# A change to a kernel

A Trainium2 kernel in raw Bass. Each change is traced through the code before it is run; then its result is given, and at the end why.

## The inputs

From the reference program:

~~~python
D_MODEL = 1024
BATCH = 1
SEQ = 1024
DEPTH = 1
DEC_BATCH = 8
DEC_SEQ = 4
PAST_LEN = 4096
PAGE_SIZE = 128
A_HEADS = 8
A_KDIM = 128
A_VDIM = D_MODEL // A_HEADS
A_KW = A_HEADS * A_KDIM
A_VW = A_HEADS * A_VDIM
A_CHUNK = 64
B_QHEADS = 16
B_KVHEADS = 2
B_HDIM = 64
B_GROUP = B_QHEADS // B_KVHEADS
B_QW = B_QHEADS * B_HDIM
B_KVW = B_KVHEADS * B_HDIM
WINDOW = 128
EPS = 1e-6
NEG = -1e30
SPLITS = (A_KW, A_KW, A_VW, A_VW, B_QW, B_KVW, B_KVW, B_QW, D_MODEL, D_MODEL)
IN_COLS = A_KW + A_KW + A_VW + A_VW + B_QW + B_KVW + B_KVW + B_QW + D_MODEL + D_MODEL
kernel_name = "hgrn2_swa_sink_gated_hybrid_step"
_drawn_inputs = setup_inputs
def setup_inputs(seed: int = 0) -> dict:
    key = jax.random.key(seed)
    ks = jax.random.split(key, 16)
    L = min(WINDOW, PAST_LEN)
    f32 = jnp.float32
    return {
        "x_prompt": jax.random.normal(ks[0], (BATCH, SEQ, D_MODEL), f32),
        "x_sample": jax.random.normal(ks[1], (DEC_BATCH, DEC_SEQ, D_MODEL), f32),
        "state_hgrn": 0.5 * jax.random.normal(ks[2], (DEPTH, DEC_BATCH, A_HEADS, A_KDIM, A_VDIM), f32),
        "cache_k": jax.random.normal(ks[3], (DEPTH, DEC_BATCH, L, B_KVHEADS, B_HDIM), f32),
        "cache_v": jax.random.normal(ks[4], (DEPTH, DEC_BATCH, L, B_KVHEADS, B_HDIM), f32),
        "norm_in": 1.0 + 0.02 * jax.random.normal(ks[5], (DEPTH, D_MODEL), f32),
        "w_in": jax.random.normal(ks[6], (DEPTH, D_MODEL, IN_COLS), f32) * D_MODEL ** -0.5,
        "lb_logits": 0.5 * jax.random.normal(ks[7], (DEPTH + 1, A_KW), f32),
        "a_gnorm": 1.0 + 0.02 * jax.random.normal(ks[8], (DEPTH, A_VDIM), f32),
        "b_sinks": 0.5 * jax.random.normal(ks[9], (DEPTH, B_QHEADS), f32),
        "w_pa": jax.random.normal(ks[10], (DEPTH, A_VW, D_MODEL), f32) * A_VW ** -0.5,
        "w_pb": jax.random.normal(ks[11], (DEPTH, B_QW, D_MODEL), f32) * B_QW ** -0.5,
        "w_out": jax.random.normal(ks[12], (DEPTH, D_MODEL, D_MODEL), f32) * D_MODEL ** -0.5,
        "norm_final": 1.0 + 0.02 * jax.random.normal(ks[13], (D_MODEL,), f32),
    }
def setup_inputs(seed=0):
    import zlib
    import numpy as np
    out = dict(_drawn_inputs(seed))
    spreads = {}
    factors = {'a_gnorm': 22.662, 'b_sinks': 200.0, 'norm_final': 20.54, 'w_pb': 4.859}
    for name, (base, spread) in spreads.items():
        noise = np.random.default_rng([zlib.crc32(name.encode()), seed]).standard_normal(out[name].shape)
        drawn = base * np.exp(spread * noise) if base else spread * noise
        out[name] = __import__('jax').numpy.asarray(drawn.astype(out[name].dtype))
    for name, factor in factors.items():
        out[name] = (out[name] * factor).astype(out[name].dtype)
    return out
~~~

## The kernel

This version passes the check below. Parts that the changes do not touch are left out, as marked.

~~~python
from contextlib import ExitStack
import concourse.bass as bass
from concourse import mybir
F32 = mybir.dt.float32
F32R = mybir.dt.float32r
I32 = mybir.dt.int32
ALU = mybir.AluOpType
ACT = mybir.ActivationFunctionType
P = 128
D = 1024
KT = D // P
SEQ = 1024
NB, DEC = 8, 4
NS = NB * DEC
T = SEQ + NS
NC = SEQ // P
SLOTS = 3
W = T // SLOTS
HEADS = 8
QH, HD = 16, 64
# ... lines 21 to 24 left out
OFF = dict(q=0, f=1024, i=2048, z=3072, qb=4096, kb=5120, vb=5248, zb=5376, ga=6400, gb=7424)
class Steps:
    def __init__(self, order):
        self.base, self.names, self.now, total = {}, {}, {}, 0
# ... lines 29 to 32 left out
    def at(self, where, step):
        phase, i = where
        return i * len(self.names[phase]) + (self.base[phase] + self.names[phase].index(step) + 1)
    def tick(self, where, step):
        phase = where[0]
        want = self.names[phase][self.now[phase] % len(self.names[phase])]
        assert want == step, f"{phase}: {step} stands where {want} is due"
        self.now[phase] += 1
        return 1
class Blocks:
    def __init__(self, first, per, i):
        self.first, self.per, self.i = first, per, i
    def __call__(self, k):
        return (self.i * self.per + (self.first + k), (self.first + k) % 2,
                self.i * (self.per // 2) + (self.first + k) // 2)
def hybrid_step(nc, x_prompt, x_sample, state_hgrn, cache_k, cache_v, norm_in, w_in, lb_logits, a_gnorm,
                b_sinks, w_pa, w_pb, w_out, norm_final, c_ident, c_causal, c_causal_s, c_batch,
                c_dist, c_slopes, c_bias_s,
                y_prompt, y_sample, st_prompt, ck_prompt, cv_prompt, st_sample, ck_sample, cv_sample):
    per_tile = lambda first, second: [f"{s}{t - d}" for t in range(NC + 2) for d, names in ((0, first), (1, second))
                                      for s in names if 0 <= t - d <= NC]
    next_head = lambda s: [s + "0", s + "1", s + "2"]
# ... lines 55 to 58 left out
    exps = [x for k in quarters for x in [f"es0_{k}", f"es1_{k}"] + units("p", k)]
# ... lines 60 to 63 left out
    exponentials = ["v0", "ebl", "ebs", "xkD", "v1", "x64", "x32", "v2", "xdq", "xdk", "xqI"]
    turned = ["vt0", "vt1", "vts"]
    act = Steps([
        ("pro", ["lb0", "lb1"] + per_tile(["ss", "ln", "rstd"], ["hi_a", "hi_b"]) + next_head("sf") + ["lnf"] + next_head("sigq") + next_head("sigz"), 1, 0),
        ("head", norms + exponentials + turned + next_head("sf")
         + ["lnf", "sigq0", "sq0", "sq1", "sqs", "sigq1", "sigq2"] + next_head("sigz"), HEADS - 1, len(norms)),
        ("last", norms + exponentials + turned + [f"k{g}{h}" for g in range(SLOTS) for h in "ab"] + ["sq0", "sq1", "sqs", "fl0", "fl1", "fls", "fx"] + next_head("sg"), 1, 0),
# ... lines 71 to 79 stand in the diff
        ("out", [f"{s}{t}" for t in range(NC + 1) for s in ("ss", "ln", "rs")], 1, 0),
    ])
    exponents = ["kf", "scan", "kDa", "kDs", "a64q", "a64k", "a32q", "a32k", "cs", "css", "xa", "xas", "xc"]
# ... lines 83 to 90 stand in the diff
        ("split_a", tiles8("l"), 1, 0),
        ("pa", next_head("m"), HEADS, 0),
        ("kv", ["sel0", "sel1", "vt1"] + next_head("z"), 1, 0),
        ("swa", softmax
         + [f"pt{n}" for n in range(1, NC, 2)] + ["h0", "h1"] + next_head("z"), HEADS - 1, 0),
        ("swa_l", softmax
         + [f"pt{n}" for n in range(1, NC, 2)] + ["h0", "h1"], 1, 0),
        ("swa_s", ["ct1"] + [f"t{u}" for u in range(4)] + ["nm0_0", "nm1_0", "dn0", "rd0"] + [f"n{u}" for u in range(4)] + ["pn", "h"], 1, 0),
# ... lines 99 to 103 left out
    pe = Steps([
        ("pro", ["par"] + [f"{s}{t}" for t in range(NC + 1) for s in ("xa", "xb")], 1, 0),
        ("head", ["vt0", "vt1", "vts", "kt0", "kt1", "kts", "p0", "p1", "ps", "u0", "u1",
                  "o0", "o1", "os", "us0", "us1", "ms0", "ms1", "mss"], HEADS - 1, 0),
        ("last", ["vt0", "vt1", "vts", "kt0", "kt1", "kts", "p0", "p1", "ps", "u0", "u1",
                  "o0", "o1", "os", "us0", "us1", "ms0", "ms1", "mss"], 1, 0),
        ("kv", ["vt0", "vt1", "vts", "kt"], 1, 0),
        ("swa", tiles8("s") + turn_order, HEADS - 1, 0),
        ("swa_l", tiles8("s") + turn_order, 1, 0),
        ("swa_s", ["ct0", "ct1", "s0", "s1", "s2", "s3", "pt", "pn", "o"], 1, 0),
        ("out", out_order, 1, 0),
    ])
    pool = Steps([
        ("pro", ["eps"], 1, 0),
        ("head", ["vexp", "s0e"], HEADS - 1, 0),
        ("last", ["vexp", "s0e"], 1, 0),
    ])
    ctx = ExitStack()
    with ctx:
# ... lines 123 to 127 left out
        ps_a, ps_b, ps_c, ps_d, ps_e = [ctx.enter_context(nc.psum_tensor(f"ps_{n}", [P, 512], F32)) for n in "abcde"]
# ... lines 129 to 133 left out
        kT = sb("kT", [P, 2, T])
        ident = sb("ident", [P, P])
        mean_m = sb("mean_m", [P, P])
        par = sb("par", [P, 32])
        lb = sb("lb", [P, HEADS])
        oml = sb("oml", [P, HEADS])
        noml = sb("noml", [P, HEADS])
# ... lines 141 to 171 left out
        S = sb("S", [P, NC, P], where=area)
        s0 = sb("s0", [P, NB, P], where=area)
        v_exp = sb("v_exp", [P, NB, P], where=area)
        E = sb("E", [P, NC + NB], where=area)
        cs = sb("cs", [P, 32 + NB], where=area)
        reset = sb("reset", [P, T], mybir.dt.bfloat16, where=area)
        causal = sb("causal", [P, P], I32, where=area)
        causal_s = sb("causal_s", [NS, NS], I32, where=area)
        batch_m = sb("batch_m", [NS, NB], where=area)
# ... lines 181 to 188 left out
        swa = ExitStack()
        zb = sb("zb", [P, T], where=swa)
        k_out = sb("k_out", [P, 2, P], where=swa)
        dist = sb("dist", [P, 2 * P], where=swa)
        bias = sb("bias", [P, 2, 2 * P], where=swa)
        sb("gate_pad", [P, T - 8 * P], where=swa)
        v_tk = sb("v_tk", [P, NC + 1, P], where=swa)
        qT = sb("qT", [P, T], where=swa)
        PT = sb("PT", [P, 3, 4, P], where=swa)
        q_s = sb("q_s", [P, NB, HEADS, DEC], where=swa)
        z_s = sb("z_s", [P, HEADS, NS], where=swa)
        stat = sb("stat", [P, 5, 2 * NC], where=swa)
        sinks = sb("sinks", [P, QH], where=swa)
        pick = sb("pick", [P, HEADS], where=swa)
        sink_m = sb("sink_m", [P, 2], where=swa)
        sinks_s = sb("sinks_s", [P, 2], where=swa)
        slopes = sb("slopes", [P, QH], where=swa)
        stat_s = sb("stat_s", [P, 5, 4], where=swa)
# ... lines 207 to 209 left out
        ck = sb("ck", [P, NB, P], where=sc)
        cv = sb("cv", [P, NB, P], where=sc)
        ckT = sb("ckT", [P, NB, P], where=sc)
        sc_s = sb("sc_s", [P, 4, P + NS], where=sc)
        sc.close()
        swa.close()
# ... lines 216 to 218 left out
        bias_s = qT[:, 0:4 * (P + NS)].rearrange("p (u k) -> p u k", u=4)
# ... lines 220 to 237 left out
        act_done, dve_done, pe_done, pool_done = sem("act_done"), sem("dve_done"), sem("pe_done"), sem("pool_done")
        w_loaded = [sem("w_loaded0"), sem("w_loaded1")]
        w_hi_ready, w_lo_ready, slot_done = sem("w_hi_ready"), sem("w_lo_ready"), sem("slot_done")
# ... lines 241 to 243 left out
        slopes_loaded, caches_loaded, bias_s_loaded = sem("slopes_loaded"), sem("caches_loaded"), sem("bias_s_loaded")
        caches_stored, wo_loaded, wo_hi_ready, wo_lo_ready = sem("caches_stored"), sem("wo_loaded"), sem("wo_hi_ready"), sem("wo_lo_ready")
# ... lines 246 to 249 left out
        w_pb_v = w_pb[0].rearrange("(s k d) c -> s d k c", s=2, d=HD)
        w_out_v = w_out[0].rearrange("(k p) c -> p k c", p=P)
        GA, KV, QZ, GB, PB = 33, 49, 50, 66, 74
        bank_of = lambda t, n: (pj + [ps_a, ps_b, ps_c, ps_d, ps_e])[(2 * t + n) % 8]
        score_bank = lambda n, h: ((ps_a, ps_b, ps_c, ps_d)[n % 4], h * 2 * P)
        pair_of = lambda m: ("swa_l", 0) if is_last(m) else ("swa", m)
# ... lines 256 to 259 left out
        span = lambda g: slice(g * W, (g + 1) * W)
        chunks = lambda a: a.rearrange("p (c t) -> p c t", c=NC)
        half = lambda g: slice(g * 512, (g + 1) * 512)
        by_head = lambda a, k: a.rearrange("p (k n h) -> p k h n", h=2, n=QU // 2)[:, k, :, :]
        now_of = lambda i: ("last", 0) if is_last(i) else ("head", i)
        prev_of = lambda i: ("pro", 0) if is_first(i) else ("head", i - 1)
        is_first = lambda i: isinstance(i, int) and i == 0
        is_last = lambda i: isinstance(i, int) and i == HEADS - 1
# ... lines 268 to 272 left out
        def _(sp):
            def load(B, src, col):
                n, p, _ = B
                if not (isinstance(n, int) and n < 2):
# ... lines 277 to 283 left out
            pro = Blocks(0, 1, 0)
# ... lines 285 to 288 left out
            sp.dma_start(g_row[:], norm_in.to_broadcast([P, D])).then_inc(g_loaded, 16)
            load_tokens(1)
            load(pro(0), w_in_v, OFF["f"])
            for t in range(2, NC + 1):
                load_tokens(t)
            load(pro(1), w_in_v, OFF["q"])
            load(pro(2), w_in_v, OFF["z"])
            sp.wait_ge(pe_done, pe.at(("pro", 0), f"xb{NC}"))
# ... lines 297 to 322 left out
            with nc.sync.Fori(1, HEADS - 1) as i:
                head(i)
            head(HEADS - 1)
            with nc.sync.Fori(1, HEADS - 1) as j:
                B = Blocks(GA, 2, j)
                load(B(1), w_pa_v, j * P)
# ... lines 329 to 339 stand in the diff
                for r in range(2):
                    sp.dma_start(w_raw[p][:, :, r * HD:(r + 1) * HD],
                                 w_in_v[:, :, bass.ds(m * HD + (off + r * QH // 2 * HD), HD)]).then_inc(w_loaded[p], 16)
# ... lines 343 to 348 stand in the diff
            sp.wait_ge(act_done, act.at(("kv", 0), "ks"))
            sp.wait_ge(dve_done, dve.at(("kv", 0), "vt1"))
            sp.dma_start(ck_prompt[0, 0].rearrange("t h d -> t (h d)"), k_out[:, 0, :]).then_inc(caches_stored, 16)
            sp.dma_start(cv_prompt[0, 0].rearrange("t h d -> t (h d)"), v_tk[:, NC - 1, :]).then_inc(caches_stored, 16)
            for m in range(NB):
                rows_m = slice(DEC * m, DEC * (m + 1))
                sp.dma_start(ck_sample[0, m, P - DEC:P].rearrange("t h d -> t (h d)"), k_out[rows_m, 1, :]).then_inc(caches_stored, 16)
                sp.dma_start(cv_sample[0, m, P - DEC:P].rearrange("t h d -> t (h d)"), v_tk[rows_m, NC, :]).then_inc(caches_stored, 16)
# ... lines 357 to 360 left out
            gb = Blocks(GB, 2, 0)
            load(gb(0), w_in_v, OFF["gb"])
            load(gb(1), w_in_v, OFF["gb"] + P)
            sp.wait_ge(pe_done, pe.at(("swa_l", 0), "t7"))
            sp.wait_ge(dve_done, dve.at(("swa_l", 0), "n15"))
# ... lines 366 to 368 left out
            def load_pb(B, col):
                n, p, _ = B
                sp.wait_ge(w_lo_ready, n - 1)
                for r in range(2):
                    sp.dma_start(w_raw[p][r * HD:(r + 1) * HD, :, :], w_pb_v[r, :, :, bass.ds(col, P)]).then_inc(w_loaded[p], 16)
            with nc.sync.Fori(0, 3) as j:
                B = Blocks(GB, 2, j)
                load(B(2), w_in_v, j * (2 * P) + (OFF["gb"] + 2 * P))
                load(B(3), w_in_v, j * (2 * P) + (OFF["gb"] + 3 * P))
# ... lines 378 to 381 left out
            def load_wo(n):
                if n == 0:
                    sp.wait_ge(dve_done, dve.at(("swa_s", 0), "h"))
# ... lines 385 to 395 left out
            sp.dma_start(g_fin[:], norm_final.rearrange("(o d) -> o d", o=1).to_broadcast([P, D])).then_inc(g_fin_loaded, 16)
# ... lines 397 to 411 left out
            sp.wait_ge(caches_stored, 16 * (4 + 2 * NB))
        @block.gpsimd
        def _(g):
# ... lines 415 to 418 left out
            pro = Blocks(0, 1, 0)
            g.memset(eps[:], EPS).then_inc(pool_done, pool.tick(("pro", 0), "eps"))
            for n in range(3):
                split_lo(pro(n))
            def head(i):
# ... lines 424 to 429 left out
                g.tensor_tensor(v_exp[0:NS], v_tok[0:NS, NC:NC + 1, :].to_broadcast([NS, NB, P]),
                                batch_m[:].rearrange("p (b o) -> p b o", o=1).to_broadcast([NS, NB, P]),
# ... lines 432 to 434 left out
                g.tensor_tensor(s0[:], s0[:], E[:, NC:NC + NB].rearrange("p (b o) -> p b o", o=1).to_broadcast([P, NB, P]),
# ... lines 436 to 453 left out
            with nc.gpsimd.Fori(0, 4) as j:
                B = Blocks(GB, 2, j)
# ... lines 456 to 470 left out
        def _(a):
            pr = ("pro", 0)
            nc.scalar.preload_act_table_set("natural_log_exp_and_others")
            def split_hi(B):
                n, p, h = B
                a.wait_ge(w_loaded[p], h * 32 + 32)
                if not (isinstance(n, int) and n < 2):
                    a.wait_ge(slot_done, n * 3 - 3)
                a.activation(w_h[p][:], w_raw[p][:], ACT.Copy).then_inc(w_hi_ready, 1)
            a.wait_ge(dve_done, dve.at(pr, "lbd1"))
# ... lines 481 to 483 left out
            pro = Blocks(0, 1, 0)
# ... lines 485 to 503 left out
            def sig(where, name, n_slot, g, out):
                a.wait_ge(slot_done, n_slot)
                a.activation(out[:, span(g)], pj[g][:, 0:W], ACT.Sigmoid).then_inc(act_done, act.tick(where, f"{name}{g}"))
            def copy(where, name, n_slot, g, out, scale=1.0):
                a.wait_ge(slot_done, n_slot)
                a.activation(out[:, span(g)], pj[g][:, 0:W], ACT.Copy, scale=scale).then_inc(act_done, act.tick(where, f"{name}{g}"))
            def log_f(where, i):
                nc.scalar.preload_act_table_set("natural_log_exp_and_others")
                a.wait_ge(act_done, act.at(where, "sf2"))
                a.activation(b[:], k[:], ACT.Ln, scale=oml[:, bass.ds(i, 1)], bias=lb[:, bass.ds(i, 1)]).then_inc(act_done, act.tick(where, "lnf"))
                nc.scalar.preload_act_table(ACT.Sigmoid)
            for n, (name, out) in enumerate((("sf", k), ("sigq", q), ("sigz", zs))):
# ... lines 516 to 519 left out
                if n + 2 < 4:
                    split_hi(pro(n + 2) if n == 0 else head_blocks(0)(0))
            def head(i):
                B, now = head_blocks(i), now_of(i)
                prev = prev_of(i)
                last = is_last(i)
                if not is_first(i):
                    nc.scalar.preload_act_table_set("natural_log_exp_and_others")
                    a.wait_ge(pe_done, pe.at(prev, "mss"))
# ... lines 529 to 533 left out
                if is_first(i):
                    nc.scalar.preload_act_table_set("natural_log_exp_and_others")
                split_hi(B(1))
                def v_copy(g):
                    a.wait_ge(slot_done, B(0)[0] * 3 + (g + 1))
                    a.activation(vT[:, span(g)], pj[g][:, 0:W], ACT.Copy).then_inc(act_done, act.tick(now, f"v{g}"))
                def exp(name, need, out, src, scale=1.0):
                    a.wait_ge(dve_done, dve.at(prev, need))
                    a.activation(out, src, ACT.Exp, scale=scale).then_inc(act_done, act.tick(now, name))
                v_copy(0)
                if not is_first(i):
                    a.wait_ge(pool_done, pool.at(prev, "s0e"))
                exp("ebl", "scan", E[:, 0:NC], chunks(b[:, 0:SEQ])[:, :, P - 1])
                exp("ebs", "scan", E[:, NC:NC + NB], b[:, SEQ:T].rearrange("p (b t) -> p b t", b=NB)[:, :, DEC - 1])
# ... lines 548 to 552 left out
                split_hi(B(2))
# ... lines 554 to 558 left out
                for n, (bank, cols) in enumerate(((ps_a, slice(0, 4)), (ps_b, slice(4, 8)))):
# ... lines 560 to 570 left out
                if last:
                    for g in range(SLOTS):
                        a.wait_ge(slot_done, B(1)[0] * 3 + (g + 1))
                        for h in range(2):
                            rows_h = slice(h * HD, (h + 1) * HD)
                            a.activation(kT[rows_h, h, span(g)], pj[g][rows_h, 0:W], ACT.Copy).then_inc(act_done, act.tick(now, f"k{g}{'ab'[h]}"))
                    split_hi(B(3))
# ... lines 578 to 584 left out
                    nc.scalar.preload_act_table(ACT.Sigmoid)
# ... lines 586 to 588 left out
                    split_hi(B(4))
                    return
                nc.scalar.preload_act_table(ACT.Sigmoid)
# ... lines 592 to 595 left out
                split_hi(B(3))
# ... lines 597 to 600 left out
                split_hi(B(4))
                a.wait_ge(dve_done, dve.at(now, "gates"))
                for g in range(SLOTS):
                    sig(now, "sigz", B(3)[0] * 3 + (g + 1), g, zs)
# ... lines 605 to 611 left out
            a.wait_ge(dve_done, dve.at(("last", 0), "hal"))
# ... lines 613 to 615 left out
            with nc.scalar.Fori(1, HEADS) as j:
                B = Blocks(GA, 2, j)
                split_hi(B(1))
# ... lines 619 to 621 left out
                split_hi(B(2))
            qz, here = Blocks(QZ, 2, 0), ("kv", 0)
            split_hi(qz(0))
            a.wait_ge(dve_done, dve.at(("pa", HEADS - 1), "m2"))
            for g in range(SLOTS):
                copy(here, "v", 3 * KV + g + 1, g, zb)
            split_hi(qz(1))
            for g in range(SLOTS):
                copy(here, "q", 3 * QZ + g + 1, g, qT, HD ** -0.5)
# ... lines 631 to 635 left out
            two_heads = lambda a: a.rearrange("p (h x) -> p h x", h=2)[:, :, 0:HD]
            a.activation(k_out[:, 0, :].rearrange("p (h d) -> p h d", h=2), two_heads(ps_d[:, 0:6 * HD]), ACT.Copy).then_inc(act_done, act.tick(here, "kt"))
            a.activation(k_out[0:NS, 1, :].rearrange("p (h d) -> p h d", h=2), two_heads(ps_e[0:NS, 0:6 * HD]), ACT.Copy).then_inc(act_done, act.tick(here, "ks"))
            split_hi(qz(2))
            for g in range(SLOTS):
                sig(here, "sigz", 3 * (QZ + 1) + g + 1, g, zb)
            split_hi(qz(3))
            def pair(m):
                B, now = Blocks(QZ, 2, m), pair_of(m)
                last = is_last(m)
                nc.scalar.preload_act_table_set("natural_log_exp_and_others")
                for k in quarters:
                    for h in range(2):
                        a.wait_ge(dve_done, dve.at(now, f"nm{h}_{k}"))
                        a.activation(by_head(stat[:, 2, :], k)[:, h, :], by_head(stat[:, 1, :], k)[:, h, :], ACT.Exp,
                                     bias=sink_m[:, h:h + 1]).then_inc(act_done, act.tick(now, f"es{h}_{k}"))
                    for u in range(QU * k, QU * (k + 1)):
# ... lines 653 to 665 stand in the diff
                    fill = slice(P if n == 0 else 0, 4 * P)
                    src = (ps_a, ps_b, ps_c)[n % 3]
                    a.activation(PT[:, n % 3, :, :].rearrange("p a q -> p (a q)")[:, fill], src[:, fill], ACT.Copy).then_inc(act_done, act.tick(now, f"pt{n}"))
                if not last:
                    nc.scalar.preload_act_table(ACT.Sigmoid)
                    a.wait_ge(dve_done, dve.at(now, "h1"))
                    for g in range(SLOTS):
                        sig(now, "sigz", B(3)[0] * 3 + (g + 1), g, zb)
                    split_hi(B(5))
            with nc.scalar.Fori(0, HEADS - 1) as m:
                pair(m)
            pair(HEADS - 1)
            here = ("swa_s", 0)
            def gate_b(where, step, B, at, g):
                a.wait_ge(slot_done, B[0] * 3 + (g + 1))
# ... lines 681 to 688 stand in the diff
            for u in range(4):
                a.activation(sc_s[:, u, :], sc_s[:, u, :], ACT.Exp, bias=stat_s[:, 1, u:u + 1], accum_out=stat_s[:, 3, u:u + 1]).then_inc(act_done, act.tick(here, f"p{u}"))
# ... lines 691 to 701 stand in the diff
            a.wait_ge(dve_done, dve.at(here, "h"))
            with nc.scalar.Fori(1, 4) as j:
                B = Blocks(GB, 2, j)
                for m in range(2):
                    for g in range(SLOTS):
                        gate_b(("gb", j - 1), f"g{3 * m + g}", B(m), bass.ds(j * 2 + m, 1), g)
                    split_hi(B(2 + m))
            a.wait_ge(slot_done, 3 * PB)
# ... lines 710 to 716 left out
            for j in range(3):
                split_hi(Blocks(PB, 2, j)(2))
                split_hi(Blocks(PB, 2, j)(3))
# ... lines 720 to 725 left out
            nc.scalar.preload_act_table_set("natural_log_exp_and_others")
# ... lines 727 to 740 left out
        def _(t):
            pr = ("pro", 0)
            def slot(B, g, xh=xn_h, xl=xn_l):
                n, p, _ = B
                if g == 0:
                    t.wait_ge(w_hi_ready, n + 1)
                    t.wait_ge(w_lo_ready, n + 1)
                passes = ((w_h[p], xh), (w_h[p], xl), (w_l[p], xh))
                for kt in range(KT):
                    for m, (w, x) in enumerate(passes):
                        mm = nc.tensor.matmul(pj[g][:, 0:W], w[:, kt, :], x[:, kt, span(g)],
                                              start=(kt == 0 and m == 0), stop=(kt == KT - 1 and m == 2))
                mm.then_inc(slot_done, 1)
            def slots(B, xh, xl, phase):
# ... lines 755 to 758 left out
                for kt in range(KT):
                    t.wait_ge(dve_done, dve.at((phase, 0), f"l{kt}"))
                    for g in range(SLOTS):
# ... lines 762 to 764 left out
                        if kt == KT - 1:
                            mm.then_inc(slot_done, 1)
            t.wait_ge(consts_loaded, 48)
            nc.tensor.transpose(ps_e[:, 0:17], rows[0:17, :], ident[0:17, 0:17]).then_inc(pe_done, pe.tick(pr, "par"))
            pro = Blocks(0, 1, 0)
            for n in range(NC + 1):
                r = tile_rows(n)
                t.wait_ge(dve_done, dve.at(pr, f"xn{n}"))
# ... lines 773 to 780 left out
                for g in range(SLOTS):
                    done = -(-(g + 1) * W // P) - 1
                    if n == min(done + 1, NC):
                        t.wait_ge(act_done, act.at(pr, f"hi_b{done}"))
                        t.wait_ge(dve_done, dve.at(pr, f"lo_b{done}"))
                        slot(pro(0), g)
            for g in range(SLOTS):
                t.wait_ge(act_done, act.at(pr, f"sf{g}"))
                slot(pro(1), g)
            for g in range(SLOTS):
                t.wait_ge(dve_done, dve.at(pr, f"q{g}"))
                slot(pro(2), g)
            def head(i):
                B, now = head_blocks(i), now_of(i)
                prev = prev_of(i)
                last = is_last(i)
# ... lines 797 to 801 left out
                for g in range(SLOTS):
                    t.wait_ge(dve_done, dve.at(prev, f"z{g}"))
                    slot(B(0), g)
                t.wait_ge(act_done, act.at(now, "v2"))
                turn(ps_a, 0, vT, range(0, 4), "vt0")
                turn(ps_b, 0, vT, range(4, 8), "vt1")
                turn(ps_e, 0, vT, [NC], "vts")
                def gate_slot(k_block, name, by, g):
                    if last and k_block == 3:
                        return
                    step = f"k{g}b" if last and k_block == 2 else f"{name}{g}"
                    t.wait_ge(by[0], by[1].at(now, step))
                    slot(B(k_block), g)
# ... lines 815 to 856 left out
                for m in range(NB):
# ... lines 858 to 878 left out
            t.wait_ge(act_done, act.at(("last", 0), "sg2"))
            slots(Blocks(GA, 2, 0)(1), hl_h, hl_l, "split_a")
            with nc.tensor.Fori(1, HEADS) as j:
                B = Blocks(GA, 2, j)
                for g in range(SLOTS):
                    t.wait_ge(dve_done, dve.at(("pa", j - 1), f"m{g}"))
                    slot(B(0), g)
                for g in range(SLOTS):
                    t.wait_ge(act_done, act.at(("pa", j - 1), f"sg{g}"))
                    slot(B(1), g, hl_h, hl_l)
            qz, here = Blocks(QZ, 2, 0), ("kv", 0)
            for g in range(SLOTS):
                t.wait_ge(dve_done, dve.at(("pa", HEADS - 1), f"m{g}"))
                slot(Blocks(KV, 1, 0)(0), g)
            for g in range(SLOTS):
                t.wait_ge(act_done, act.at(here, f"v{g}"))
                slot(qz(0), g)
# ... lines 896 to 901 left out
            for h in range(2):
                nc.tensor.transpose(ps_d[:, h * P:(h + 1) * P], kT[:, h, SEQ - P:SEQ], ident[:, :])
                mm = nc.tensor.transpose(ps_e[0:NS, h * P:(h + 1) * P], kT[:, h, SEQ:T], ident[:, :])
            mm.then_inc(pe_done, pe.tick(here, "kt"))
            for g in range(SLOTS):
                t.wait_ge(act_done, act.at(here, f"q{g}"))
                slot(qz(1), g)
            def pair(m):
# ... lines 910 to 917 stand in the diff
                    for h in range(2):
                        bank, o = score_bank(n, h)
                        lo = P if n == 0 else 0
# ... lines 921 to 929 stand in the diff
                    if n >= 3:
                        if n % 2:
                            t.wait_ge(act_done, act.at(now, f"pt{n - 3}"))
                        else:
                            t.wait_ge(dve_done, dve.at(now, f"pt{n - 3}"))
                    for h in range(2):
# ... lines 936 to 939 left out
                def out(n):
                    bank, o = (ps_d, ps_e)[n // 4], (n % 4) * P
                    if n % 2:
                        t.wait_ge(dve_done, dve.at(now, f"pt{n}"))
                    else:
                        t.wait_ge(act_done, act.at(now, f"pt{n}"))
                    for h in range(2):
                        rows_h = slice(h * HD, (h + 1) * HD)
                        for w in range(1 if n == 0 else 0, 2):
                            mm = nc.tensor.matmul(bank[rows_h, o:o + P], v_tk[:, n - 1 + w, rows_h], PT[:, n % 3, 2 * h + w, :],
                                                  start=(w == 0 or n == 0), stop=(w == 1))
# ... lines 951 to 956 stand in the diff
                        turn(n + 3)
                if not last:
# ... lines 959 to 976 stand in the diff
                h, grp = u // 2, u % 2
                rows_h = slice(h * HD, (h + 1) * HD)
                bank, o = (ps_c, ps_d)[h], grp * 2 * P
                for j in range(4):
                    m = 4 * grp + j
                    q_m = q_s[rows_h, m, :, :].rearrange("p g t -> p (g t)")
# ... lines 983 to 988 stand in the diff
            mm.then_inc(pe_done, pe.tick(here, "pt"))
            for u in range(4):
                mm = nc.tensor.transpose(ps_b[0:NS, u * P:(u + 1) * P], sc_s[:, u, P:P + NS], ident[:, :])
            mm.then_inc(pe_done, pe.tick(here, "pn"))
            t.wait_ge(act_done, act.at(here, "pt"))
            t.wait_ge(dve_done, dve.at(here, "pn"))
            for u in range(4):
                h, grp = u // 2, u % 2
                rows_h = slice(h * HD, (h + 1) * HD)
                nc.tensor.matmul(ps_e[rows_h, grp * P:(grp + 1) * P], v_tk[0:NS, NC, rows_h], PT_n[:, u, :], start=True, stop=True)
                for j in range(4):
                    o = grp * P + 32 * j
# ... lines 1001 to 1009 stand in the diff
                    for g in range(SLOTS):
                        t.wait_ge(act_done, act.at(("gb", j - 1), f"g{3 * m + g}") - SLOTS)
                        slot(B(m), g)
            t.wait_ge(act_done, act.at(("gb", 2), "g5"))
            slots(Blocks(PB, 2, 0)(0), xn_h, xn_l, "split_b")
            for g in range(SLOTS):
                t.wait_ge(dve_done, dve.at(("pb", 0), f"g{g}"))
                slot(Blocks(PB, 2, 0)(1), g)
            with nc.tensor.Fori(1, 4) as j:
                B = Blocks(PB, 2, j)
                for m in range(2):
                    for g in range(SLOTS):
                        t.wait_ge(dve_done, dve.at(("pb", j), f"g{3 * m + g}") - 2 * SLOTS)
                        slot(B(m), g)
            here = ("out", 0)
            def token_tile(n, m, kt):
                r = tile_rows(n)
                cols = slice(n * P, n * P + r)
# ... lines 1028 to 1048 left out
        def _(v):
            pr = ("pro", 0)
            tt = nc.vector.tensor_tensor
            v.wait_ge(pe_done, pe.at(pr, "par"))
            v.tensor_copy(par[:, 0:17], ps_e[:, 0:17]).then_inc(dve_done, dve.tick(pr, "par"))
            v.wait_ge(dve_done, dve.at(pr, "par"))
            tt(lbt[:, 2, :], par[:, 0:8], par[:, 8:16], ALU.max).then_inc(dve_done, dve.tick(pr, "lbm"))
            v.wait_ge(dve_done, dve.at(pr, "lbm"))
            tt(lbt[:, 0, :], par[:, 0:8], lbt[:, 2, :], ALU.subtract).then_inc(dve_done, dve.tick(pr, "lbd0"))
            tt(lbt[:, 1, :], par[:, 8:16], lbt[:, 2, :], ALU.subtract).then_inc(dve_done, dve.tick(pr, "lbd1"))
            v.wait_ge(act_done, act.at(pr, "lb1"))
            tt(lbt[:, 2, :], lbt[:, 0, :], lbt[:, 1, :], ALU.add).then_inc(dve_done, dve.tick(pr, "lbs"))
            v.wait_ge(dve_done, dve.at(pr, "lbs"))
            v.reciprocal(lbt[:, 2, :], lbt[:, 2, :]).then_inc(dve_done, dve.tick(pr, "lbr"))
            v.wait_ge(dve_done, dve.at(pr, "lbr"))
            tt(lb[:], lbt[:, 0, :], lbt[:, 2, :], ALU.mult).then_inc(dve_done, dve.tick(pr, "lb"))
            v.wait_ge(dve_done, dve.at(pr, "lb"))
# ... lines 1066 to 1073 stand in the diff
                    r = tile_rows(t)
                    v.wait_ge(act_done, act.at(pr, f"rstd{t}"))
                    if t >= 2:
                        v.wait_ge(pe_done, pe.at(pr, f"xb{t - 2}"))
                    v.scalar_tensor_tensor(out=x_n[t % 2][0:r, :], in0=x_t[t][0:r, :], scalar=rstd[0:r, 1, t:t + 1], in1=g_row[0:r, :],
                                           op0=ALU.mult, op1=ALU.mult).then_inc(dve_done, dve.tick(pr, f"xn{t}"))
                if t >= 1:
                    u = t - 1
                    for n, (bank, s) in enumerate(turn_banks(u)):
                        v.wait_ge(act_done, act.at(pr, f"hi_{s}{u}"))
                        at = (slice(None), slice(4 * n, 4 * n + 4), slice(u * P, u * P + tile_rows(u)))
                        tt(xn_l[at], bank[:].rearrange("p (k t) -> p k t", k=4)[:, :, 0:tile_rows(u)], xn_h[at].bitcast(F32),
                           ALU.subtract).then_inc(dve_done, dve.tick(pr, f"lo_{s}{u}"))
# ... lines 1087 to 1092 stand in the diff
            v.memset(reset[:], 1.0).then_inc(dve_done, dve.tick(pr, "reset"))
            v.wait_ge(dve_done, dve.at(pr, "reset"))
            v.memset(reset[:, 0:SEQ:P], 0.0).then_inc(dve_done, dve.tick(pr, "reset_p"))
            v.memset(reset[:, SEQ:T:DEC], 0.0).then_inc(dve_done, dve.tick(pr, "reset_s"))
            def gated(where, name, g, out):
                v.wait_ge(act_done, act.at(where, f"{'sigq' if name == 'q' else 'sigz'}{g}"))
                tt(out[:, span(g)], out[:, span(g)], pj[g][:, 0:W], ALU.mult).then_inc(dve_done, dve.tick(where, f"{name}{g}"))
            def exponents_of(now, i):
# ... lines 1101 to 1105 left out
                v.tensor_scalar(k[:], k[:], noml[:, bass.ds(i, 1)], oml[:, bass.ds(i, 1)], ALU.mult, ALU.add).then_inc(dve_done, done("kf"))
                if now[0] == "pro":
                    v.wait_ge(dve_done, dve.at(pr, "reset_s"))
                v.tensor_tensor_scan(b[:], reset[:], b[:], 0.0, ALU.mult, ALU.add).then_inc(dve_done, done("scan"))
                need(dve, dve_done, "scan")
                bc = chunks(b[:, 0:SEQ])
                bs = b[:, SEQ:T].rearrange("p (b t) -> p b t", b=NB)
                tt(chunks(kD[:, 0:SEQ]), bc[:, :, P - 1:P].to_broadcast([P, NC, P]), bc, ALU.subtract).then_inc(dve_done, done("kDa"))
                tt(kD[:, SEQ:T].rearrange("p (b t) -> p b t", b=NB), bs[:, :, DEC - 1:DEC].to_broadcast([P, NB, DEC]), bs, ALU.subtract).then_inc(dve_done, done("kDs"))
                for h, d in ((64, d64), (32, d32)):
                    n = SEQ // (2 * h)
                    bh = b[:, 0:SEQ].rearrange("p (c s t) -> p c s t", s=2, t=h)
                    mid = bh[:, :, 0, h - 1:h].to_broadcast([P, n, h])
# ... lines 1119 to 1124 left out
                v.scalar_tensor_tensor(out=dk[:, 0:SEQ].rearrange("p (c t) -> p c t", t=32), in0=cs[:, 0:32].rearrange("p (c o) -> p c o", o=1).to_broadcast([P, 32, 32]),
                                       scalar=0.5, in1=bd, op0=ALU.mult, op1=ALU.subtract).then_inc(dve_done, done("xa"))
                v.scalar_tensor_tensor(out=dk[:, SEQ:T].rearrange("p (c t) -> p c t", t=DEC), in0=cs[:, 32:40].rearrange("p (c o) -> p c o", o=1).to_broadcast([P, NB, DEC]),
# ... lines 1128 to 1135 left out
            def head(i):
                now = now_of(i)
                prev = prev_of(i)
                last = is_last(i)
# ... lines 1140 to 1146 left out
                v.wait_ge(dve_done, dve.at(prev, "q2"))
# ... lines 1148 to 1179 left out
                for n, bank in enumerate((ps_a, ps_b)):
                    v.copy_predicated(att[:, 4 * n:4 * n + 4, :], causal[:].rearrange("p (o t) -> p o t", o=1).to_broadcast([P, 4, P]),
                                      bank[:].rearrange("p (c t) -> p c t", c=4)).then_inc(dve_done, done(f"att{n}"))
                v.copy_predicated(att_s[:], causal_s[:], ps_e[0:NS, 256:256 + NS]).then_inc(dve_done, done("atts"))
                def gate(name, squared, bank, cols, src):
                    need(act, act_done, squared)
                    v.scalar_tensor_tensor(out=ha[:, bass.ds(i, 1), cols], in0=bank[:, src].rearrange("p (o t) -> p o t", o=1), scalar=par[:, 16:17],
                                           in1=zs[:, cols].rearrange("p (o t) -> p o t", o=1), op0=ALU.mult, op1=ALU.mult).then_inc(dve_done, done(name))
                if not last:
                    exponents_of(now, i + 1)
                    gated(now, "q", 0, q)
                gate("gate0", "sq0", ps_e, half(0), slice(0, 512))
                gate("gate1", "sq1", ps_c, half(1), slice(0, 512))
                gate("gates", "sqs", ps_d, slice(SEQ, T), slice(0, NS))
                if not last:
# ... lines 1195 to 1199 left out
                if last:
# ... lines 1201 to 1216 left out
            def merge_a(B, j):
                gate = ("last", 0) if isinstance(j, int) else ("pa", j - 1)
                for g in range(SLOTS):
                    v.wait_ge(act_done, act.at(gate, f"sg{g}"))
                    v.wait_ge(slot_done, B(1)[0] * 3 + (g + 1))
# ... lines 1222 to 1225 left out
            here = ("kv", 0)
            v.wait_ge(slopes_loaded, 64)
            for h in range(2):
                v.tensor_tensor_reduce(out=bias[:, h, 0:8], in0=sinks[:, 8 * h:8 * h + 8], in1=pick[:], scale=1.0, scalar=0.0,
                                       op0=ALU.mult, op1=ALU.add, accum_out=sinks_s[:, h:h + 1]).then_inc(dve_done, dve.tick(here, f"sel{h}"))
            v.wait_ge(pe_done, pe.at(here, "vt1"))
            v.tensor_copy(v_tk[:, 4:8, :], ps_b[:].rearrange("p (c v) -> p c v", c=4)).then_inc(dve_done, dve.tick(here, "vt1"))
# ... lines 1233 to 1239 left out
            def normalise(now, k, st, first, last, target, keys):
                v.wait_ge(act_done, act.at(now, f"p{last - 1}"))
                tt(st[:, 3, first:last], st[:, 3, first:last], st[:, 2, first:last], ALU.add).then_inc(dve_done, dve.tick(now, f"dn{k}"))
                v.wait_ge(dve_done, dve.at(now, f"dn{k}"))
                v.reciprocal(st[:, 4, first:last], st[:, 3, first:last]).then_inc(dve_done, dve.tick(now, f"rd{k}"))
# ... lines 1245 to 1247 left out
            def pair(m):
                now = pair_of(m)
                last = is_last(m)
                keys = lambda u: slice(P if u < 2 else 0, 2 * P)
                for h in range(2):
                    v.tensor_scalar(bias[:, h, :], dist[:], slopes[:, bass.ds(m + 8 * h, 1)], None, ALU.mult).then_inc(dve_done, dve.tick(now, f"b{h}"))
# ... lines 1254 to 1263 left out
                v.tensor_copy(q_s[:, :, bass.ds(m, 1), :], qT[:, SEQ:T].rearrange("p (b o t) -> p b o t", b=NB, o=1)).then_inc(dve_done, dve.tick(now, "qs"))
# ... lines 1265 to 1273 left out
                for n in range(1, NC, 2):
# ... lines 1275 to 1278 left out
                    v.tensor_copy(PT[:, n % 3, :, :].rearrange("p a q -> p (a q)"), src[:]).then_inc(dve_done, dve.tick(now, f"pt{n}"))
# ... lines 1280 to 1304 left out
            tt(for_g(hb[:, :, SEQ:T]), ps_e[:, 0:2 * P].rearrange("p (b g t) -> p g b t", b=NB, g=HEADS), for_g(z_s[:]), ALU.mult).then_inc(dve_done, dve.tick(here, "h"))
            split_rows("split_b", hb, xn_h, xn_l)
            with nc.vector.Fori(0, 4) as j:
                B, now = Blocks(PB, 2, j), ("pb", j)
                for m in range(2):
                    for g in range(SLOTS):
                        s_, at = 3 * m + g, bass.ds(j * 2 + m, 1)
                        v.wait_ge(slot_done, B(m)[0] * 3 + (g + 1))
# ... lines 1313 to 1334 left out
def shape_constants():
# ... lines 1336 to 1338 left out
    dist = np.arange(P)[:, None] - (np.arange(2 * P)[None, :] - P)
    slopes = np.float32(2.0) ** (np.float32(-8.0) * np.arange(1, QH + 1, dtype=np.float32) / np.float32(QH))
# ... lines 1341 to 1374 left out
~~~

## The check

Each version is built for the chip and then run in the instruction-level simulator with its race detector on. The run must end, and the outputs must be finite and agree with the reference within bounds. A version can fail by a data race, a semaphore race, a deadlock, NaN or inf, wrong values, a read of memory that it has not written, or a refusal by the build. The simulator fills memory that was never written with NaN and refuses most reads of bytes that still belong to an earlier tile.

## Change 1, to the kernel above

~~~diff
--- before.py
+++ after.py
@@ -71,9 +71,9 @@
         ("split_a", tiles8("h"), 1, 0),
         ("pa", next_head("sg"), HEADS - 1, 0),
         ("kv", next_head("v") + next_head("q") + ["vt0", "vts", "kt", "ks"] + next_head("sigz"), 1, 0),
-        ("swa", exps + next_head("q") + [f"pt{n}" for n in range(0, NC, 2)] + next_head("sigz"), HEADS - 1, 0),
+        ("swa", exps + ["q0", "q1", "pt0", "q2", "pt2", "pt4", "pt6"] + next_head("sigz"), HEADS - 1, 0),
         ("swa_l", exps + [f"pt{n}" for n in range(0, NC, 2)], 1, 0),
-        ("swa_s", ["ct0", "es0_0", "es1_0"] + [f"p{u}" for u in range(4)] + ["pt"] + [f"g{n}" for n in range(6)], 1, 0),
+        ("swa_s", ["g0", "g1", "g2", "ct0", "es0_0", "es1_0"] + [f"p{u}" for u in range(4)] + ["pt", "g3", "g4", "g5"], 1, 0),
         ("gb", [f"g{n}" for n in range(6)], HEADS // 2 - 1, 0),
         ("split_b", tiles8("h"), 1, 0),
         ("split_m", tiles8("h"), 1, 0),
@@ -83,8 +83,8 @@
     products = ["kD", "m64q", "m64k", "m32q", "m32k", "dqm", "dkm", "qIm", "kt0", "kt1", "kts"]
     chain = [f"s{c}" for c in range(1, NC + 1)]
     dve = Steps([
-        ("pro", ["par", "lbm", "lbd0", "lbd1", "lbs", "lbr", "lb", "oml", "noml", "ones", "zkT0", "zkT1"]
-         + per_tile(["xn"], ["lo_a", "lo_b"]) + ["att0", "atts0", "zk_a", "zk_b", "zv_a", "zv_b", "reset", "reset_p", "reset_s"] + exponents + next_head("q") + next_head("z"), 1, 0),
+        ("pro", ["par", "lbm", "lbd0", "lbd1", "lbs", "lbr", "lb", "oml", "noml", "ones"]
+         + per_tile(["xn"], ["lo_a", "lo_b"]) + ["att0", "atts0", "zkT0", "zkT1", "zk_a", "zk_b", "zv_a", "zv_b", "reset", "reset_p", "reset_s"] + exponents + next_head("q") + next_head("z"), 1, 0),
         ("head", ["ha"] + products + chain + ["att0", "att1", "atts"] + exponents + ["q0", "gate0", "gate1", "gates", "q1",
                   "so0", "so1", "q2", "z0", "z1", "z2"], HEADS - 1, 1),
         ("last", ["ha"] + products + chain + ["att0", "att1", "atts", "gate0", "gate1", "gates", "so0", "so1", "hal"], 1, 0),
@@ -329,11 +329,6 @@
                 load(B(2), w_in_v, j * P + (OFF["ga"] + P))
             load(Blocks(GA, 2, HEADS - 1)(1), w_pa_v, (HEADS - 1) * P)
             load(Blocks(KV, 1, 0)(0), w_in_v, OFF["vb"])
-            sp.wait_ge(slot_done, SLOTS * KV)
-            sp.dma_start(dist[:], c_dist).then_inc(slopes_loaded, 16)
-            sp.dma_start(slopes[:], c_slopes[:, 0:QH]).then_inc(slopes_loaded, 16)
-            sp.dma_start(pick[:], c_slopes[:, QH:QH + 8]).then_inc(slopes_loaded, 16)
-            sp.dma_start(sinks[:], b_sinks.to_broadcast([P, QH])).then_inc(slopes_loaded, 16)
             def load_pair(B, off, m):
                 n, p, _ = B
                 sp.wait_ge(w_lo_ready, n - 1)
@@ -343,6 +338,11 @@
             qz = Blocks(QZ, 2, 0)
             load_pair(qz(0), OFF["qb"], 0)
             load_pair(qz(1), OFF["zb"], 0)
+            sp.wait_ge(slot_done, SLOTS * KV)
+            sp.dma_start(dist[:], c_dist).then_inc(slopes_loaded, 16)
+            sp.dma_start(slopes[:], c_slopes[:, 0:QH]).then_inc(slopes_loaded, 16)
+            sp.dma_start(pick[:], c_slopes[:, QH:QH + 8]).then_inc(slopes_loaded, 16)
+            sp.dma_start(sinks[:], b_sinks.to_broadcast([P, QH])).then_inc(slopes_loaded, 16)
             for new, old in ((ck_sample, cache_k), (cv_sample, cache_v)):
                 sp.dma_start(new[0, :, 0:P - DEC].rearrange("b t h d -> b (t h d)"),
                              old[0, :, DEC:P].rearrange("b t h d -> b (t h d)")).then_inc(caches_stored, 16)
@@ -653,13 +653,19 @@
                         keys = slice(P if u < 2 else 0, 2 * P)
                         a.activation(scores[:, u, keys], scores[:, u, keys], ACT.Exp, bias=stat[:, 1, u:u + 1],
                                      accum_out=stat[:, 3, u:u + 1]).then_inc(act_done, act.tick(now, f"p{u}"))
+                def queries(g):
+                    if not last:
+                        copy(now, "q", B(2)[0] * 3 + (g + 1), g, qT, HD ** -0.5)
                 if not last:
                     a.wait_ge(pe_done, pe.at(now, "s7"))
                     a.wait_ge(dve_done, dve.at(now, "qs"))
-                    for g in range(SLOTS):
-                        copy(now, "q", B(2)[0] * 3 + (g + 1), g, qT, HD ** -0.5)
-                    split_hi(B(4))
+                for g in range(2):
+                    queries(g)
                 for n in range(0, NC, 2):
+                    if n == 2:
+                        queries(2)
+                        if not last:
+                            split_hi(B(4))
                     a.wait_ge(pe_done, pe.at(now, f"t{n}"))
                     if n >= 3:
                         a.wait_ge(pe_done, pe.at(now, f"o{n - 3}"))
@@ -681,8 +687,15 @@
                 a.activation(sgb[:, at, span(g)], pj[g][:, 0:W].rearrange("p (o t) -> p o t", o=1), ACT.Sigmoid)\
                  .then_inc(act_done, act.tick(where, step))
             gb = Blocks(GB, 2, 0)
+            nc.scalar.preload_act_table(ACT.Sigmoid)
+            a.wait_ge(dve_done, dve.at(("swa_l", 0), "h1"))
+            a.wait_ge(caches_stored, 16 * (4 + 2 * NB))
+            for g in range(SLOTS):
+                gate_b(here, f"g{g}", gb(0), slice(0, 1), g)
+            nc.scalar.preload_act_table_set("natural_log_exp_and_others")
             a.wait_ge(pe_done, pe.at(here, "ct0"))
             a.activation(ckT[:, 0:4, :], ps_a[:].rearrange("p (c v) -> p c v", c=4), ACT.Copy).then_inc(act_done, act.tick(here, "ct0"))
+            split_hi(gb(2))
             for h in range(2):
                 a.wait_ge(dve_done, dve.at(here, f"nm{h}_0"))
                 a.activation(stat_s[:, 2, 2 * h:2 * h + 2], stat_s[:, 1, 2 * h:2 * h + 2], ACT.Exp, bias=sinks_s[:, h:h + 1]).then_inc(act_done, act.tick(here, f"es{h}_0"))
@@ -691,11 +704,6 @@
             a.wait_ge(pe_done, pe.at(here, "pt"))
             a.activation(PT_s.rearrange("p a q -> p (a q)"), ps_a[:], ACT.Copy).then_inc(act_done, act.tick(here, "pt"))
             nc.scalar.preload_act_table(ACT.Sigmoid)
-            a.wait_ge(dve_done, dve.at(("swa_l", 0), "h1"))
-            a.wait_ge(caches_stored, 16 * (4 + 2 * NB))
-            for g in range(SLOTS):
-                gate_b(here, f"g{g}", gb(0), slice(0, 1), g)
-            split_hi(gb(2))
             for g in range(SLOTS):
                 gate_b(here, f"g{3 + g}", gb(1), slice(1, 2), g)
             split_hi(gb(3))
@@ -910,8 +918,8 @@
                 B, now = Blocks(QZ, 2, m), pair_of(m)
                 prev = ("swa", m - 1)
                 last = is_last(m)
-                z_prev = lambda g: dve.at(("kv", 0), f"z{g}") if isinstance(m, int) and m == 0 else dve.at(prev, f"z{g}")
-                t.wait_ge(dve_done, z_prev(2))
+                z_prev = lambda g: dve.at(prev, f"z{g}")
+                t.wait_ge(dve_done, dve.at(prev, "h1"))
                 for n in range(NC):
                     if n >= 4:
                         t.wait_ge(dve_done, dve.at(now, f"t{2 * (n - 4) + 1}"))
@@ -921,9 +929,12 @@
                         mm = nc.tensor.matmul(bank[:, o + lo:o + 2 * P], qT[:, n * P:(n + 1) * P],
                                               kT[:, h, (n - 1) * P + lo:(n + 1) * P], start=True, stop=True)
                     mm.then_inc(pe_done, pe.tick(now, f"s{n}"))
-                if not last:
-                    for g in range(SLOTS):
-                        slot(B(2), g)
+                nxt = Blocks(GB, 2, 0)(0) if last else B(2)
+                def next_slot(g):
+                    t.wait_ge(dve_done, z_prev(g))
+                    slot(nxt, g)
+                for g in range(2):
+                    next_slot(g)
                 def turn(n):
                     bank = (ps_a, ps_b, ps_c)[n % 3]
                     t.wait_ge(dve_done, dve.at(now, f"n{2 * n + 1}"))
@@ -951,6 +962,7 @@
                     mm.then_inc(pe_done, pe.tick(now, f"o{n}"))
                 for n in range(3):
                     turn(n)
+                next_slot(2)
                 for n in range(NC):
                     out(n)
                     if n + 3 < NC:
@@ -959,18 +971,20 @@
                     for g in range(SLOTS):
                         t.wait_ge(act_done, act.at(now, f"q{g}"))
                         slot(B(3), g)
+            t.wait_ge(act_done, act.at(("kv", 0), "ks"))
+            t.wait_ge(dve_done, dve.at(("kv", 0), "vt1"))
             with nc.tensor.Fori(0, HEADS - 1) as m:
                 pair(m)
             pair(HEADS - 1)
             here, gb = ("swa_s", 0), Blocks(GB, 2, 0)
-            for g in range(SLOTS):
-                slot(gb(0), g)
             t.wait_ge(caches_loaded, 32)
             t.wait_ge(dve_done, dve.at(("swa_l", 0), "h1"))
             for n, bank in enumerate((ps_a, ps_b)):
                 for j in range(4):
                     mm = nc.tensor.transpose(bank[:, j * P:(j + 1) * P], ck[:, 4 * n + j, :], ident[:, :])
                 mm.then_inc(pe_done, pe.tick(here, f"ct{n}"))
+            t.wait_ge(act_done, act.at(here, "g0"))
+            slot(gb(1), 0)
             t.wait_ge(act_done, act.at(here, "ct0"))
             t.wait_ge(dve_done, dve.at(here, "ct1"))
             for u in range(4):
@@ -983,6 +997,9 @@
                     nc.tensor.matmul(bank[32 * j:32 * j + 32, o:o + P], q_m, ckT[rows_h, m, :], start=True, stop=True)
                     mm = nc.tensor.matmul(bank[32 * j:32 * j + 32, o + P:o + P + NS], q_m, kT[rows_h, h, SEQ:T], start=True, stop=True)
                 mm.then_inc(pe_done, pe.tick(here, f"s{u}"))
+            for g in (1, 2):
+                t.wait_ge(act_done, act.at(here, f"g{g}"))
+                slot(gb(1), g)
             t.wait_ge(dve_done, dve.at(here, "n3"))
             for u in range(4):
                 mm = nc.tensor.transpose(ps_a[:, u * P:(u + 1) * P], sc_s[:, u, 0:P], ident[:, :])
@@ -1001,9 +1018,6 @@
                     mm = nc.tensor.matmul(ps_e[rows_h, o:o + 32], cv[:, 4 * grp + j, rows_h], PT_s[:, u, 32 * j:32 * j + 32],
                                           start=False, stop=True, skip_group_check=True)
             mm.then_inc(pe_done, pe.tick(here, "o"))
-            for g in range(SLOTS):
-                t.wait_ge(act_done, act.at(here, f"g{g}"))
-                slot(gb(1), g)
             with nc.tensor.Fori(1, 4) as j:
                 B = Blocks(GB, 2, j)
                 for m in range(2):
@@ -1066,8 +1080,6 @@
             v.tensor_scalar(oml[:], lb[:], -1.0, 1.0, ALU.mult, ALU.add).then_inc(dve_done, dve.tick(pr, "oml"))
             v.tensor_scalar(noml[:], lb[:], 1.0, -1.0, ALU.mult, ALU.add).then_inc(dve_done, dve.tick(pr, "noml"))
             v.memset(mean_m[:], 1.0 / P).then_inc(dve_done, dve.tick(pr, "ones"))
-            for h in range(2):
-                v.memset(kT[(1 - h) * HD:(2 - h) * HD, h, :], 0.0).then_inc(dve_done, dve.tick(pr, f"zkT{h}"))
             v.wait_ge(g_loaded, 16)
             for t in range(NC + 2):
                 if t <= NC:
@@ -1087,6 +1099,8 @@
             v.wait_ge(pe_done, pe.at(pr, f"xb{NC}"))
             v.memset(att[:], 0.0).then_inc(dve_done, dve.tick(pr, "att0"))
             v.memset(att_s[:], 0.0).then_inc(dve_done, dve.tick(pr, "atts0"))
+            for h in range(2):
+                v.memset(kT[(1 - h) * HD:(2 - h) * HD, h, :], 0.0).then_inc(dve_done, dve.tick(pr, f"zkT{h}"))
             for name, a in (("zk", k_tok[:, NC, :]), ("zv", v_exp[:].rearrange("p b v -> p (b v)"))):
                 v.memset(a[NS:2 * NS], 0.0).then_inc(dve_done, dve.tick(pr, name + "_a"))
                 v.memset(a[2 * NS:P], 0.0).then_inc(dve_done, dve.tick(pr, name + "_b"))
~~~

### Trace

1. Hunks, in order.
 - Act `Steps`: "swa" becomes q0, q1, pt0, q2, pt2, pt4, pt6 and still ends with sigz; "swa_s" starts with g0-g2 and ends pt, g3-g5.
 - DVE `Steps`: `zkT0`, `zkT1` move behind `atts0`.
 - SP: the dist/slopes/pick/sinks loads move behind two `load_pair` calls; `slopes_loaded`, `w_raw`.
 - Act `pair`: the copies to `qT` are split around `pt0`, and `split_hi(B(4))` moves; `pj`, `qT`, `w_h`.
 - Act swa_s: gates g0-g2 and `split_hi(gb(2))` move up; `sgb` block 0, table sets.
 - PE `pair`: the opening wait becomes `h1`; slots are taken with per-g waits; the last pair takes `gb(0)`; `pj`, `ps_a`-`ps_e`.
 - PE: waits on `ks` and `vt1` before the pairs; the `gb(1)` slots are spread over swa_s.
 - DVE: the `kT` memsets move.

2. Act ticks. In `pair` the issue order is the exps, `queries(0)`, `queries(1)`, then n=0: `pt0`; n=2: `queries(2)`, `split_hi`, `pt2`; then pt4, pt6, then sigz. This is the list. For the last pair `queries` does nothing and swa_l holds only the exps and the pt steps. In swa_s the order is g0-g2, ct0, es0_0, es1_0, p0-p3, pt, g3-g5, again the list. DVE pro: att0, atts0, zkT0, zkT1, zk_a; the code gives att, att_s, the two kT memsets, then the zk loop. No tick assertion fires.

3. Does the wait `dve.at(prev, "h1")` mean the right thing at m=0? `prev` is ("swa", -1), so the value is base_swa minus len(swa) plus the place of h1. swa ends h0, h1, z0, z1, z2, so the value is base_swa-3. kv is sel0, sel1, vt1, z0, z1, z2 and precedes swa directly, so base_swa-3 is kv's `vt1`. Likewise z_g at -1 gives kv's z_g. The symbolic form is the one the Fori branch already used, as m there is not an int. At m=7 prev is ("swa", 6), the last looped trip.

4. Scores now start before z2. What do s0-s3 overwrite? Banks ps_a-ps_d. From the previous pair, ps_d and ps_e hold the outputs that DVE reads at h0/h1, which the wait covers. ps_a-ps_c were read by the pt copies: the DVE odd ones stand before h1, and for the Act even ones PE itself waited in `out(n)` with `act.at(now, f"pt{n}")`. From n=4 the wait on `t{2 * (n - 4) + 1}` is unchanged. At m=0, ps_d, ps_e, ps_a and ps_c were read by Act steps kt, ks, vt0, vts, all at or before `ks`, and ps_b by DVE `vt1`; both waits are new and stand before the Fori. They also order the writes of `v_tk` before `out`.

5. Is `qT` written before the scores read it? PE waited `act.at(now, f"q{g}")` for g=0..2 ahead of `slot(B(3), g)` in the previous pair, and kv's q0-q2 ahead of `slot(qz(1), g)`. The other way, Act rewrites qT only after `s7` and `qs`, both still waited before `queries(0)`. That closes both directions.

6. pj[g]: `next_slot(g)` waits z_prev(g), the last reader of the old zb product; sigz{g} precedes it because DVE `gated` waits for it. Act q_g reads B(2) after its own slot_done count, and `slot(B(3), g)` waits q_g. In pair 7, `nxt` is block 66, equal to QZ+14+2, so the slot_done arithmetic does not shift. Its hi split was made in pair 6 as B(4)=50+12+4=66, and block 67 as B(5). SP loads gb(0) and gb(1) before its wait on swa_l's t7, so PE does not wait for a load that waits for PE.

7. Can the new interleaving cycle? PE: s0-s7, slots 0 and 1, t0-t2, slot 2, then out(0) waiting pt0. Act: q0 and q1 need slots 0 and 1; pt0 needs t0; q2 needs slot 2; pt2 needs t2. Every one is issued by PE before `out(0)`, apart from later pt steps, whose turns follow earlier outs. PE slot 0 waits DVE z0 of the previous pair, which waits sigz0, which needs B(3) slots issued at the end of that pair. s4 waits t1, which DVE reaches after z2. `split_hi(B(4))` waits slot_done (QZ+2m+3)*3, all of B(2); it stands behind q2, so w_h of that parity is no longer read. No cycle.

8. PT slots: Act pt0 writes PT[0], read last by o6 of the previous pair. Act waits t0 of this pair, and the Trainium skill's TensorE page states matmuls complete in program order, so o6 is finished. The transposes are matmuls too.

9. swa_s on PE and Act. Act g0-g2 wait slot_done 199, 200, 201 (66*3+g+1), the swa_l h1, and `caches_stored` 320 = 16*20, all issued by SP earlier. PE issues ct0 and ct1 and then waits g0 for pj[0]; Act g0 needs h1, block 66 and `caches_stored`. Act ct0 needs PE ct0, issued ahead of that wait. `split_hi(gb(2))` is block 68 and needs slot_done 201, reached with gb(0); SP loads block 68 after t7 and n15 of swa_l and w_lo of block 66. The gb(1) slots 1 and 2 wait g1 and g2. g3-g5 need 202-204; PE issues those before its wait on n3, so Act's pt (PE pt, after n3) is not blocked. The gb loop's first wait, ("gb",0) g0 minus 3, is base_gb-2, now and before g3, the last reader of pj[0]; swa_s still ends with g3-g5.

10. Is `sgb` block 0 written too early? Its allocation is in left-out lines. The printed pads (`zb` T, then k_out, dist, bias and `gate_pad` of T-1024 columns, 2T in all) suggest block 0 lies over `zb`. zb's product with the outputs ends by swa_l's h1, which is waited, and the store of k_out is waited through caches_stored. ckT, sc_s, stat_s, q_s, z_s and qT (bias_s) are separate allocations behind that pad. The printed layout points to no overlap, but the deciding line is not shown.

11. Table sets: Sigmoid is preloaded before g0, the log/exp set before es0_0 and p0-p3, and Sigmoid again before g3. Copies run between; the Trainium skill's ScalarE page says copy stands in every set. No Exp runs under the wrong set.

12. SP order. `load_pair(qz(0))` needs w_lo_ready 49, and qz(1) needs 50, thus the KV split: Act makes it at j=7 as GA+2*7+2=49, and its slot_done need is 144, below the 147 SP waits later. DVE `sel0` waits slopes_loaded 64, and nothing in those two loads waits on DVE's kv steps. The dist destination keeps its guard `slot_done >= SLOTS*KV`. The four loads still sum to 64.

13. kT memsets: the zeroed rows are the complement of `kT[rows_h, h, ...]` that Act writes in "last", so the two never meet. First readers are the kv transposes and the scores, far behind the pro phase's DVE counts that PE waits for (q0, z0, the head steps). kT holds written bytes in both halves by then.

14. Weighing: the riskiest access is the scores' early write to ps_d and ps_e at a pair's start, closed by the `h1` wait and, at m=0, by the waits on `ks` and `vt1`. The early sgb write remains the only point resting on unseen layout. No fault follows from the printed lines, so the version is expected to pass.

Verdict before the run: it passes the check (chance of passing: 88 in 100).

### Result

The version passed the check.

## Why change 1 passed

A near version failed with a data race:

~~~text
PsumBankConflict: PSUM bank conflict (core 0): PE WRITE(ps_a) and the earlier Activation READ(ps_a) both use PSUM bank 3, partitions 0-31, and nothing orders them: the earlier instruction is Activation instruction #392 and engine PE is only synchronized with Activation instructions through #391.
Prior Instruction I-1192 : ACT Activation wait:S[pe_done]>=172 out=[dt.float32@v_tk_set:[[1152, 128], [1, 512]]] in=[dt.float32@ps_a_set:[[512, 128], [1, 512]], 0, 1, 0] func=ActivationFunctionType.Copy  update:S[act_done]++1
[cut]
~~~

From that version to this one:

~~~diff
--- before.py
+++ after.py
@@ -919,11 +919,6 @@
                 prev = ("swa", m - 1)
                 last = is_last(m)
-                z_prev = lambda g: dve.at(("kv", 0), f"z{g}") if isinstance(m, int) and m == 0 else dve.at(prev, f"z{g}")
-                if isinstance(m, int) and m == 0:
-                    t.wait_ge(act_done, act.at(("kv", 0), "q2"))
-                    t.wait_ge(act_done, act.at(("kv", 0), "ks"))
-                    t.wait_ge(dve_done, dve.at(("kv", 0), "vt1"))
-                else:
-                    t.wait_ge(dve_done, dve.at(prev, "h1"))
+                z_prev = lambda g: dve.at(prev, f"z{g}")
+                t.wait_ge(dve_done, dve.at(prev, "h1"))
                 for n in range(NC):
                     if n >= 4:
@@ -977,4 +972,6 @@
                         t.wait_ge(act_done, act.at(now, f"q{g}"))
                         slot(B(3), g)
+            t.wait_ge(act_done, act.at(("kv", 0), "ks"))
+            t.wait_ge(dve_done, dve.at(("kv", 0), "vt1"))
             with nc.tensor.Fori(0, HEADS - 1) as m:
                 pair(m)
~~~

The weak place is the first pair's early scores. `score_bank` puts s0 into `ps_a`, while the `kv` phase's Activation copies may still be reading that bank. The original `t.wait_ge(dve_done, z_prev(2))` covered this: kv's z2 follows its sigmoids, which stand after `ks`. The new `dve.at(prev, "h1")` at m=0 equals kv's `vt1` and implies no Activation step from `vt0` on.

The near version put its waits on `ks` and `vt1` under `isinstance(m, int) and m == 0`. Inside `nc.tensor.Fori(0, HEADS - 1)` m is symbolic and pair(7) is not 0, so that branch was never taken. PE had waited Activation only through `q2`, for `slot(qz(1), g)`. The next Activation step in the list is `vt0`. The message fits: #392 copies `ps_a` to `v_tk`, and PE is synchronized through #391. That #392 is `vt0` is likely; its printed operands fit, but its line is left out.

Here `t.wait_ge(act_done, act.at(("kv", 0), "ks"))` and the `vt1` wait stand before the Fori and always execute. The rule comes from the message and from the Trainium skill's PSUM page: engines sharing a bank and quadrant must be ordered. The simulator pass settles nothing about the chip.

The trace in hindsight. The forecast was right. Step 4 decided it, with step 3's alias `base_swa-3` equal to kv's `vt1`.

Step 12 is false in "Act makes it at j=7": `split_hi` increments `w_hi_ready`, while SP's `load_pair` waits `w_lo_ready`. The printed `split_lo` calls stand on gpsimd; the block number 49 and the 144 are right for the hi half.

Step 14 is false in "early write to ps_d and ps_e": `score_bank` uses `ps_a` to `ps_d`, and the near version's conflict was on `ps_a`. The closing waits it names are the right ones.

Step 10 rested on left-out lines for the place of `sgb`; the pass settles that doubt for the simulator. Step 4's `vt0` and `vts` banks were also partly unseen.

To carry over. When a wait is weakened so that work starts earlier, list every reader that the old wait covered transitively, and check that a first-trip wait inside a `Fori` body is not guarded by a Python test that the symbolic index never meets.
